# A change to a kernel

A Trainium2 kernel in raw Bass. Each change is traced through the code before it is run; then its result is given, and at the end why.

## The inputs

From the reference program:

~~~python
D_MODEL = 1024
BATCH = 1
SEQ = 512
DEPTH = 2
GRID_W = 64
CTX_LEN = 256
F32 = jnp.float32
EPS = 1e-6
NEG = -1e30
N_MOD = 9
FFN_RESIDUAL = 0.5
D_FF = 256 * math.ceil(8 * D_MODEL / 3 / 256)
HEAD_DIM = 64
A_Q_HEADS = D_MODEL // (2 * HEAD_DIM)
A_KV_HEADS = max(1, A_Q_HEADS // 4)
WINDOW = 128
BLOCK = 128
ROPE_BASE = 10000.0
R_DIM = 64
R_HEADS = D_MODEL // (2 * R_DIM)
R_CHUNK = 128
R_MIN_EXP = 5.0
A_Q_W = A_Q_HEADS * HEAD_DIM
A_KV_W = A_KV_HEADS * HEAD_DIM
R_W = R_HEADS * R_DIM
Q_WIDTHS = (A_Q_W, R_W, R_W)
KV_WIDTHS = (A_KV_W, A_KV_W, R_W, R_W)
Q_SIDE = sum(Q_WIDTHS)
IN_W = Q_SIDE + sum(KV_WIDTHS)
MIX_W = A_Q_W + R_W
HY_EMB = 33
HY_ORDER = 64
HY_SHORT = 3
HY_MAX_DECAY = math.log(1e-2) / 0.3
HY_MIN_DECAY = math.log(1e-2) / 1.5
N_EVEN = (DEPTH + 1) // 2
N_ODD = DEPTH // 2
kernel_name = 'hybrid_swa_retention_hyena_prefix_dit'
_drawn_inputs = setup_inputs
def setup_inputs(seed: int = 0) -> dict:
    key = jax.random.key(seed)
    ks = iter(jax.random.split(key, 32))
    D = D_MODEL
    def nrm(shape, s):
        return jax.random.normal(next(ks), shape, F32) * s
    expo = jnp.arange(R_HEADS, dtype=F32) + R_MIN_EXP
    decay0 = jnp.log(2.0 ** expo - 1.0)
    return {
        'x': nrm((BATCH, SEQ, D), 1.0),
        'c': nrm((BATCH, D), 1.0),
        'ctx': nrm((BATCH, CTX_LEN, D), 1.0),
        'c_ctx': nrm((D,), 1.0),
        'w_mod': nrm((DEPTH, D, N_MOD * D), 0.5 * D ** -0.5),
        'b_mod': nrm((DEPTH, N_MOD * D), 0.02),
        'norm_pre': 1.0 + nrm((DEPTH, 3, D), 0.02),
        'norm_post': 1.0 + nrm((DEPTH, 3, D), 0.02),
        'ffn_gate': nrm((DEPTH, 2, D, D_FF), D ** -0.5),
        'ffn_up': nrm((DEPTH, 2, D, D_FF), D ** -0.5),
        'ffn_down': nrm((DEPTH, 2, D_FF, D), D_FF ** -0.5),
        'mix_w_in': nrm((N_EVEN, D, IN_W), D ** -0.5),
        'attn_sink': nrm((N_EVEN, A_Q_HEADS), 0.5),
        'ret_decay': decay0 + nrm((N_EVEN, 2, R_HEADS), 0.1),
        'mix_w_out': nrm((N_EVEN, MIX_W, D), MIX_W ** -0.5),
        'hy_w_in': nrm((N_ODD, D, 3 * D), D ** -0.5),
        'hy_b_in': nrm((N_ODD, 3 * D), 0.02),
        'hy_short_w': nrm((N_ODD, HY_SHORT, 3 * D), HY_SHORT ** -0.5),
        'hy_short_b': nrm((N_ODD, 3 * D), 0.02),
        'hy_f0': nrm((N_ODD, HY_EMB, HY_ORDER), HY_EMB ** -0.5),
        'hy_fb0': nrm((N_ODD, HY_ORDER), 0.1),
        'hy_f1': nrm((N_ODD, HY_ORDER, HY_ORDER), HY_ORDER ** -0.5),
        'hy_fb1': nrm((N_ODD, HY_ORDER), 0.1),
        'hy_f2': nrm((N_ODD, HY_ORDER, HY_ORDER), HY_ORDER ** -0.5),
        'hy_fb2': nrm((N_ODD, HY_ORDER), 0.1),
        'hy_f3': nrm((N_ODD, HY_ORDER, 2 * D), 0.05 * HY_ORDER ** -0.5),
        'hy_freq': 1.0 + nrm((N_ODD, HY_ORDER), 0.02),
        'hy_bias': nrm((N_ODD, D), 1.0),
        'hy_w_out': nrm((N_ODD, D, D), D ** -0.5),
    }
def setup_inputs(seed=0):
    import zlib
    import numpy as np
    out = dict(_drawn_inputs(seed))
    spreads = {}
    factors = {'norm_pre': 3.172,
     'norm_post': 5.307,
     'attn_sink': 64.0,
     'hy_b_in': 6.024,
     'hy_short_b': 5.597,
     'hy_fb0': 4.56,
     'hy_fb1': 4.791,
     'hy_fb2': 2.941,
     'hy_freq': 8.0}
    for name, (base, spread) in spreads.items():
        noise = np.random.default_rng([zlib.crc32(name.encode()), seed]).standard_normal(out[name].shape)
        drawn = base * np.exp(spread * noise) if base else spread * noise
        out[name] = jnp.asarray(drawn.astype(out[name].dtype))
    for name, factor in factors.items():
        out[name] = (out[name] * factor).astype(out[name].dtype)
    return out
~~~

## The kernel

This version passes the check below. Parts that the changes do not touch are left out, as marked.

~~~python
from contextlib import ExitStack
import math
import numpy as np
import concourse.bass as bass
from concourse import mybir
F32 = mybir.dt.float32
F32R = mybir.dt.float32r
ALU = mybir.AluOpType
ACT = mybir.ActivationFunctionType
AX = mybir.AxisListType
P = 128
D = 1024
KT = D // P
SEQ = 512
CTX = 256
ALL = SEQ + CTX
D_FF = 2816
FT = D_FF // P
HALF_TILES = (12, 10)
HEAD = 64
HEADS = 8
EPS = 1e-6
NEG = -1e30
QK_SCALE = HEAD ** -0.5
RING = 4
BANKS = 4
IN_TILES = 22
MASK_W = 3 * P
G_LOW = -2 * P
G_W = 11 * P
HB = 256
POS_TILES = 8
HID = 64
EMB = 33
NMOD = 9
SHIFT, SCALE, GATE = range(3)
AK, AV, AQ, RV, RK, RQ, RG = [12], [13], [0, 1, 2, 3], [18, 19, 20, 21], [14, 15, 16, 17], [4, 5, 6, 7], [8, 9, 10, 11]
ORDER = AK + AV + AQ + RV + RK + RQ + RG
WITH_CTX = AK + AV + RV + RK
ROTATED = [t for t in ORDER if t in AK + AQ + RK + RQ]
VALUES = AV + RV
KEY_TILES = ALL // P
UNITS = HEADS * (SEQ // P)
ITEMS = HEADS * KEY_TILES
ZERO = 3 * P - G_LOW
LAG = 2
PAIR_ITEMS = 2 * KEY_TILES
def items_of(s):
    return range(min(ITEMS + LAG, ITEMS * s // UNITS), min(ITEMS + LAG, ITEMS * (s + 1) // UNITS))
def step_of(item):
    return next(s for s in range(2 * UNITS) if item in items_of(s))
PAIR_END = [step_of(PAIR_ITEMS * (t + 1) - 1 + LAG) for t in range(HEADS // 2)]
TABLE_AT = [step_of(KEY_TILES * h + 3) for h in range(HEADS)]
INVERTED = 3
MIX_STEPS = PAIR_END[-1] + INVERTED + 4
# ... lines 56 to 72 left out
    def __init__(self, src, blocks, cols, mods=None):
        self.src, self.blocks, self.cols, self.mods = src, blocks, cols, mods
        self.first = 0
        self.layers = ()
def build(nc, io):
    stages = []
    def stage(name, src, blocks, cols, mods=None):
        s = Stage(src, blocks, cols, mods)
        s.first = stages[-1][1].first + stages[-1][1].blocks if stages else 0
        stages.append((name, s))
        return s
    ffns = []
# ... lines 85 to 96 left out
    ffns[3][2].layers, ffns[3][3].layers = (0, 1), (2,)
# ... lines 98 to 104 left out
    def cols_of(b):
        return next(s.cols for _, s in stages if s.first <= b < s.first + s.blocks)
    with ExitStack() as ctx:
        def sb(name, shape, dt=F32):
            return ctx.enter_context(nc.sbuf_tensor(name, shape, dt))
        def sem(name):
            return ctx.enter_context(nc.semaphore(name))
        with ExitStack() as r:
            h_hi = r.enter_context(nc.sbuf_tensor("h_hi", [P, KT, SEQ], F32R))
            h_lo = r.enter_context(nc.sbuf_tensor("h_lo", [P, KT, SEQ], F32R))
# ... lines 115 to 122 left out
        gain_out = sb("gain_out", [P, 2, 3, 2, KT])
# ... lines 124 to 129 left out
        ones = sb("ones", [P, P])
        eps = sb("eps", [P, 1])
        prod = sb("prod", [P, 2, SEQ])
        square = sb("square", [P, 2, SEQ])
        sumsq = sb("sumsq", [P, SEQ])
        rms = sb("rms", [P, 4])
        rinv = sb("rinv", [P, 4])
        full = sb("full", [P, 2, SEQ])
        rinv_wide = full[:, 0, :].rearrange("p (t c) -> p t c", t=4)
        rot = sb("rot", [P, P])
        head_ones = sb("head_ones", [P, P])
        sign = sb("sign", [P, 2])
        sink = sb("sink", [P, HEADS])
# ... lines 143 to 146 left out
        filt_dram = nc.dram_tensor("filt_dram", (2, P, 3, 4, 512), F32).ap()
# ... lines 148 to 153 left out
        def rb(name, shape, dt=F32):
            return scopes[-1].enter_context(nc.sbuf_tensor(name, shape, dt))
# ... lines 156 to 210 left out
                u_f = [spectra[0], raw[:].rearrange("p b (m c) -> p (b m) c", c=512).rearrange("p (j m) c -> p j m c", j=2)]
                y_f = [spectra[1], spectra[0]]
        psum = ctx.enter_context(nc.psum_tensor("psum", [P, 8, 512], F32))
        DOWN_BANK, STAT, RBC, MODP, MODT = (4, 3), 5, 5, 6, 7
        raw_landed = [sem(f"raw_landed{i}") for i in range(RING)]
        hi_split, lo_split, block_done, result_read = map(sem, ("hi_split", "lo_split", "block_done", "result_read"))
        silu_ready, act_hi_ready, act_ready = map(sem, ("silu_ready", "act_hi_ready", "act_ready"))
# ... lines 218 to 222 left out
        square_ready, square_used = sem("square_ready"), sem("square_used")
        stat_ready, rms_ready, rinv_ready, wide_ready, rbc_ready = map(
            sem, ("stat_ready", "rms_ready", "rinv_ready", "wide_ready", "rbc_ready"))
        norm_ready, full_ready, h_hi_ready, h_ready, x_ready = map(
            sem, ("norm_ready", "full_ready", "h_hi_ready", "h_ready", "x_ready"))
        stored = sem("stored")
        side_loaded, padded, dve_step = sem("side_loaded"), sem("padded"), sem("dve_step")
# ... lines 230 to 285 left out
        LOADS = 9
# ... lines 287 to 297 left out
                def step(i, last):
                    for j in range(4):
                        load_block(first + 4 * i + j, j, first, s.src[4 * i + j])
# ... lines 301 to 325 left out
        def _(pe):
# ... lines 327 to 329 left out
            def three(out, w, cols, hi, lo, start, stop):
                slot, c = w
                pe.matmul(out, w_hi[:, slot, c:c + P], hi, start=start, stop=False)
                pe.matmul(out, w_hi[:, slot, c:c + P], lo, start=False, stop=False)
                return pe.matmul(out, w_lo[:, slot, c:c + P], hi, start=False, stop=stop)
            def mod_units(g, ks):
                for k in ks:
                    pe.wait_ge(mod_landed[k % RING], 16 * (2 * g + k // RING + 1))
                    for j in range(4):
                        ins = pe.matmul(psum[32 * j:32 * j + 32, MODP, 0:256], c_silu[:, k, :],
                                        mod_raw[:, k % RING, 256 * j:256 * j + 256],
                                        start=(k == 0), stop=(k == 7), tile_position=(0, 32 * j))
                    ins.then_inc(mod_used, 1)
            def mod_turn(g):
                pe.wait_ge(mod_row_ready, g + 1)
                for half in range(2):
                    ins = pe.transpose(psum[:, MODT, half * P:half * P + P], mod_row[:, half * P:half * P + P], ident[:, :])
                ins.then_inc(mod_turned, 1)
# ... lines 348 to 358 left out
            def gate_up(s, T):
                b0, p0, g0 = s.first, at["p"], at["group"]
                h0 = at["h"]
                def step(i, last):
                    for j in range(4):
                        pe.wait_ge(lo_split, RING + b0 + 4 * i + j + 1)
                        pe.wait_ge(result_read, p0 + 4 * i + j + 1)
                        bank = (p0 + j) % 4
                        slot = (b0 + j) % RING
                        for k in range(KT):
                            if j == 0:
                                pe.wait_ge(h_ready, h0 - KT + k + 1)
                            ins = three(psum[:, bank, 0:T], (slot, k * P), P, h_hi[:, k, 0:T], h_lo[:, k, 0:T],
                                        k == 0, k == KT - 1)
                        ins.then_inc(block_done, 1)
                        if s.mods:
                            mod_units(g0 + i, ((0, 1, 2), (3, 4, 5), (6, 7), ())[j])
                    if s.mods:
                        mod_turn(g0 + i)
                stepped(pe, s.blocks // 4, step, s.layers, hidden)
                at["p"] += s.blocks
                at["f"] += s.blocks // 2
                if s.mods:
                    at["group"] += s.blocks // 4
            def down(s, T, tiles):
                b0, p0, g0, f0 = s.first, at["p"], at["group"], at["f"] - tiles
                per = tiles // 2
                def step(i, last):
                    for dd in range(2):
                        bank = DOWN_BANK[dd]
                        if dd or not isinstance(i, int) or i:
                            pe.wait_ge(result_read, BANKS + p0 + 2 * i + dd - 1)
                        for half in range(2):
                            j = 2 * dd + half
                            slot = (b0 + j) % RING
                            pe.wait_ge(lo_split, RING + b0 + 4 * i + j + 1)
                            for t in range(per):
                                f = half * per + t
                                if dd == 0 and (f == 0 or f == tiles - 1):
                                    pe.wait_ge(act_ready, f0 + (tiles - 1 if f == 0 else tiles))
                                ins = three(psum[:, bank, 0:T], (slot, t * P), P, act_hi[:, f, 0:T], act_lo[:, f, 0:T],
                                            f == 0, f == tiles - 1)
                            ins.then_inc(block_done, 1)
                            if s.mods:
                                mod_units(g0 + i, ((0, 1, 2), (3, 4, 5), (6, 7), ())[j])
                    if s.mods:
                        mod_turn(g0 + i)
                stepped(pe, s.blocks // 4, step, s.layers, hidden)
                at["p"] += s.blocks // 2
                if s.mods:
                    at["group"] += s.blocks // 4
            def norm(T, fill=False):
                n = at["norm"]
                nt = T // P
                pe.wait_ge(square_used, KT * (n + 1))
                for t in range(nt):
                    ins = pe.matmul(psum[:, STAT, t:t + 1], sumsq[:, t * P:t * P + P], ones[:, 0:1], start=True, stop=True)
                ins.then_inc(stat_ready, 1)
                if fill:
                    mod_units(at["group"], list(range(8)))
                pe.wait_ge(wide_ready, n + 1)
                for t in range(nt):
                    ins = pe.matmul(psum[:, RBC, t * P:t * P + P], rinv_wide[:, t, :], ident[:, :], start=True, stop=True)
                ins.then_inc(rbc_ready, 1)
                at["norm"] += 1
                if fill:
                    mod_turn(at["group"])
                    at["group"] += 1
            def ffn(ss, T):
                if ss not in ffns[0:2]:
                    norm(T)
                at["h"] += KT
                gate_up(ss[0], T)
                if ss is ffns[1]:
                    norm(SEQ)
                down(ss[1], T, HALF_TILES[0])
                gate_up(ss[2], T)
                down(ss[3], T, HALF_TILES[1])
                norm(T, fill=ss is ffns[0])
            pe.wait_ge(zeroed, 3)
            pe.wait_ge(c_ready, 1)
            mod_units(0, list(range(8)))
            pe.wait_ge(loaded, 16 * LOADS)
            norm(CTX)
            mod_turn(0)
            mod_units(1, list(range(8)))
            norm(SEQ)
            mod_turn(1)
            at["group"] += 2
            ffn(ffns[0], SEQ)
            ffn(ffns[1], CTX)
            def mixer_in():
                norm(CTX)
                at["h"] += 2 * KT
                rotated = values = 0
                def after(tile):
# ... lines 455 to 554 left out
            def project(s, ready):
                for d in range(s.blocks):
                    b = s.first + d
                    pe.wait_ge(lo_split, RING + b + 1)
                    pe.wait_ge(result_read, at["p"] + 1)
                    for k in range(KT):
                        if d == 0:
                            ready(k)
                        ins = three(psum[:, at["p"] % 4, :], (b % RING, k * P), P, h_hi[:, k, :], h_lo[:, k, :],
                                    k == 0, k == KT - 1)
                    ins.then_inc(block_done, 1)
                    at["p"] += 1
            mixer_in()
            attention_retention()
            project(mix_out, lambda k: pe.wait_ge(att_out_ready, k + 1) if k < 4 else pe.wait_ge(ret_out_ready, k - 3))
            norm(SEQ)
            ffn(ffns[2], SEQ)
            ffn(ffns[3], SEQ)
            def make_filter():
                pe.wait_ge(side_loaded, 16 * 11)
                pe.wait_ge(padded, 4)
                pe.wait_ge(result_read, at["p"] + BANKS)
                pe.wait_ge(hid_ready, 3)
                for c in range(2):
                    for t in range(POS_TILES):
                        n = c * POS_TILES + t
                        if n >= 2:
                            pe.wait_ge(taps_ready, n - 1)
                        col = (D if t < 4 else 0) + c * 512
                        pe.matmul(psum[:, 6 + n % 2, :], hid[:, 0, t * P:t * P + P], f3[:, col:col + 512],
                                  start=True, stop=True).then_inc(taps_sum, 1)
                    for a in range(4):
                        n = 4 * c + a
                        pe.wait_ge(taps_ready, POS_TILES * c + 2 * a + 2)
                        if n:
                            pe.wait_ge(piece_ready, n)
                        for m in range(4):
                            for k in range(2):
                                ins = pe.matmul(psum[:, m, :], dft_f[:, k, m, :], taps[:, 2 * a + k, :], start=(k == 0), stop=(k == 1))
                        ins.then_inc(piece_sum, 1)
            def hyena():
                norm(SEQ)
                at["h"] += KT
                def turn(d):
                    pe.wait_ge(u_t_ready, d + 1)
# ... lines 600 to 643 left out
            make_filter()
            hyena()
            project(hy_out, lambda k: pe.wait_ge(g_split, k + 1))
            norm(SEQ)
            ffn(ffns[4], SEQ)
        @block.scalar
        def _(act):
            at = {"p": 0, "f": 0, "norm": 0, "xr": 0, "pre": 0}
            def split_hi(b0, i, cols):
                slot = b0 % RING
                act.wait_ge(raw_landed[slot], 16 * (i + b0 // RING + 1))
                act.wait_ge(block_done, b0 + 4 * i + 1)
                act.activation(w_hi[:, slot, 0:cols], raw[:, slot, 0:cols], ACT.Copy).then_inc(hi_split, 1)
            def ahead(s, i, rel, last):
                if last and s.first + 4 * i + rel >= total_blocks:
                    return
                cols = cols_of(s.first + 4 * i + rel) if last else s.cols
                split_hi(s.first + rel, i, cols)
# ... lines 662 to 664 left out
            def gate_up(s, T):
                b0, p0, f0 = s.first, at["p"], at["f"]
                def step(i, last):
                    for j in range(2):
                        ahead(s, i, 2 * j + 2, last)
                        ahead(s, i, 2 * j + 3, last)
                        bank = (p0 + 2 * j) % 4
                        act.wait_ge(block_done, RING + b0 + 4 * i + 2 * j + 1)
                        act.activation(silu[:, j, 0:T], psum[:, bank, 0:T], ACT.Silu).then_inc(silu_ready, 1)
                        act.wait_ge(result_read, BANKS + p0 + 4 * i + 2 * j + 2)
                        act.activation(act_hi[:, bass.ds(2 * i + j, 1), 0:T], prod[:, j:j + 1, 0:T],
                                       ACT.Copy).then_inc(act_hi_ready, 1)
                stepped(act, s.blocks // 4, step, s.layers, hidden)
                at["p"] += s.blocks
                at["f"] += s.blocks // 2
            def down(s, T, final):
                n0, p0 = KT * at["norm"], at["p"]
                def step(i, last):
                    for dd in range(2):
                        ahead(s, i, 2 * dd + 2, last)
                        ahead(s, i, 2 * dd + 3, last)
                        if final:
                            act.wait_ge(result_read, BANKS + p0 + 2 * i + dd + 1)
                            act.wait_ge(square_used, n0 + 2 * i + dd - 1)
                            act.activation(square[:, dd:dd + 1, 0:T], y[:, bass.ds(2 * i + dd, 1), 0:T],
                                           ACT.Square).then_inc(square_ready, 1)
                stepped(act, s.blocks // 4, step, s.layers, hidden)
                at["p"] += s.blocks // 2
            def copy_piece(n):
                act.wait_ge(piece_sum, n + 1)
                if n >= 2:
                    act.wait_ge(filt_ready, 3 * ((n - 1) // 4) + (n - 1) % 4)
                act.activation(piece[:, n % 2], psum[:, 0:4, :], ACT.Copy).then_inc(piece_ready, 1)
            def square_x(src, T, base, piece_at=()):
                n0 = KT * at["norm"]
                for d in range(KT):
                    if base is not None:
                        act.wait_ge(x_ready, base + d + 1)
                    if n0 + d >= 2:
                        act.wait_ge(square_used, n0 + d - 1)
                    act.activation(square[:, d % 2, 0:T], src[:, d, 0:T], ACT.Square).then_inc(square_ready, 1)
                    if d in piece_at:
                        copy_piece(piece_at.index(d))
            def norm(T):
                n = at["norm"]
                act.wait_ge(stat_ready, n + 1)
                act.activation(rms[:, 0:T // P], psum[:, STAT, 0:T // P], ACT.Sqrt, bias=eps[:, 0:1],
                               scale=1.0 / D).then_inc(rms_ready, 1)
                at["norm"] += 1
            def adaln_in(T, layer, i, who, hi):
                c0 = KT * at["pre"]
                for d in range(KT):
                    act.wait_ge(norm_ready, c0 + d + 1)
                    if d >= 2:
                        act.wait_ge(h_ready, c0 + d - 1)
                    act.activation(full[:, d % 2, 0:T], prod[:, d % 2, 0:T], ACT.Identity,
                                   bias=mod[:, layer, 3 * i, who, d:d + 1],
                                   scale=gain_in[:, layer, i, who, d:d + 1]).then_inc(full_ready, 1)
                    act.wait_ge(full_ready, c0 + d + 1)
                    act.activation(hi[:, d, 0:T], full[:, d % 2, 0:T], ACT.Copy).then_inc(h_hi_ready, 1)
                at["pre"] += 1
            def ffn(ss, T, layer, i, who, src, chain):
                if ss not in ffns[0:2]:
                    norm(T)
                if ss is not ffns[1]:
                    adaln_in(T, layer, i, who, h_hi)
                gate_up(ss[0], T)
                if ss is ffns[1]:
                    norm(SEQ)
                down(ss[1], T, False)
                gate_up(ss[2], T)
                down(ss[3], T, True)
                norm(T)
                if ss is ffns[0]:
                    adaln_in(CTX, 0, 0, 1, h_hi)
                if chain:
                    square_x(src, T, at["xr"], (3, 7) if ss is ffns[3] else ())
                at["xr"] += KT
# ... lines 743 to 761 left out
            def split_ahead(b):
                if b + 2 < total_blocks:
                    split_hi(b + 2, 0, cols_of(b + 2))
# ... lines 765 to 837 left out
                def ret_out(t):
                    act.wait_ge(oval_ready, t + 1)
                    act.activation(h_hi[:, 4 + t, :], full[:, 0, :], ACT.Copy).then_inc(ret_hi_ready, 1)
# ... lines 841 to 860 left out
                        ret_out(PAIR_END.index(s - INVERTED - 2))
            def project(s):
                n0, p0 = KT * at["norm"], at["p"]
                for d in range(KT):
                    split_ahead(s.first + d)
                    act.wait_ge(result_read, BANKS + p0 + d + 1)
                    act.wait_ge(square_used, n0 + d - 1)
                    act.activation(square[:, d % 2, :], y[:, d, :], ACT.Square).then_inc(square_ready, 1)
                at["p"] += KT
            mixer_in()
# ... lines 871 to 877 left out
            def make_filter():
                for n in range(2, 8):
                    copy_piece(n)
# ... lines 881 to 933 left out
        def _(dve):
# ... lines 935 to 940 left out
            def split_lo(b0, i, cols):
                slot = b0 % RING
                dve.wait_ge(hi_split, b0 + 4 * i + 1)
                ins = dve.tensor_tensor(w_lo[:, slot, 0:cols], raw[:, slot, 0:cols], w_hi[:, slot, 0:cols].bitcast(F32),
                                        ALU.subtract)
                ins.then_inc(lo_split, 1)
            def ahead(s, i, rel, last):
                if last and s.first + 4 * i + rel >= total_blocks:
                    return
                cols = cols_of(s.first + 4 * i + rel) if last else s.cols
                split_lo(s.first + rel, i, cols)
            def mod_copy(g):
                dve.wait_ge(mod_used, RING + 8 * g + 8)
                dve.tensor_copy(mod_row[:, :], psum[:, MODP, 0:256]).then_inc(mod_row_ready, 1)
            def mod_finish(g, layer, v):
                dve.wait_ge(mod_turned, g + 1)
                turned = psum[:, MODT, 0:256].rearrange("p (h j c) -> p c j h", h=2, j=4)
                for who in range(2):
                    dst = mod[:, layer, bass.ds(v, 1), who, :].rearrange("p o (j h) -> p (o j) h", h=2)
                    bias = b_mod[:, layer, bass.ds(v, 1), :].rearrange("p o (j h) -> p (o j) h", h=2)
                    ins = dve.tensor_tensor(dst, turned[:, who], bias, ALU.add)
                ins.then_inc(mod_ready, 1)
# ... lines 963 to 970 left out
            def make_filter(c):
                for d in range(3):
                    n = 4 * c + d + 1
                    dve.wait_ge(piece_ready, n + 1)
                    if c:
                        dve.wait_ge(filt_stored[d], 16)
                    new, old = piece[:, n % 2], piece[:, (n - 1) % 2]
                    dve.scalar_tensor_tensor(filt[:, d, 0:2, :], old[:, 2:4, :], sign[:, 1:2], new[:, 0:2, :], ALU.mult, ALU.add)
                    dve.scalar_tensor_tensor(filt[:, d, 2:4, :], old[:, 0:2, :], sign[:, 0:1], new[:, 2:4, :], ALU.mult,
                                             ALU.add).then_inc(filt_ready, 1)
            def gain_pre(layer, i):
                dve.wait_ge(mod_ready, at["group"])
                for who in range(2):
                    ins = dve.scalar_tensor_tensor(gain_in[:, layer, i, who, :], mod[:, layer, 3 * i + SCALE, who, :], 1.0,
                                                   g_pre[:, layer, i, :], ALU.add, ALU.mult)
                ins.then_inc(dve_step, 1)
            def gain_post(layer, i, w):
                dve.wait_ge(mod_ready, at["group"])
                for who in range(2):
                    ins = dve.scalar_tensor_tensor(gain_out[:, layer, i, who, :], mod[:, layer, 3 * i + GATE, who, :], w,
                                                   g_post[:, layer, i, :], ALU.mult, ALU.mult)
                ins.then_inc(dve_step, 1)
# ... lines 993 to 1008 left out
            def gate_up(s, T):
                b0, p0, f0, g0 = s.first, at["p"], at["f"], at["group"]
                def step(i, last):
                    for j in range(2):
                        ahead(s, i, 2 * j + 2, last)
                        ahead(s, i, 2 * j + 3, last)
                        if s.mods and j == 1:
                            mod_copy(g0 + i)
                        bank = (p0 + 2 * j + 1) % 4
                        dve.wait_ge(block_done, RING + b0 + 4 * i + 2 * j + 2)
                        dve.wait_ge(silu_ready, f0 + 2 * i + j + 1)
                        ins = dve.tensor_tensor(prod[:, j, 0:T], psum[:, bank, 0:T], silu[:, j, 0:T], ALU.mult)
                        ins.then_inc(result_read, 2)
                        dve.wait_ge(act_hi_ready, f0 + 2 * i + j + 1)
                        dve.wait_ge(result_read, BANKS + p0 + 4 * i + 2 * j + 2)
                        fl = bass.ds(2 * i + j, 1)
                        dve.tensor_tensor(act_lo[:, fl, 0:T], prod[:, j:j + 1, 0:T], act_hi[:, fl, 0:T].bitcast(F32),
                                          ALU.subtract).then_inc(act_ready, 1)
                    if s.mods:
                        mod_finish(g0 + i, s.mods[0], s.mods[1] + i)
                stepped(dve, s.blocks // 4, step, s.layers, hidden)
                at["p"] += s.blocks
                at["f"] += s.blocks // 2
                if s.mods:
                    at["group"] += s.blocks // 4
            def add_square(n, T, d):
                dve.wait_ge(square_ready, n + 1)
                if d is not None and d == 0:
                    dve.tensor_copy(sumsq[:, 0:T], square[:, 0, 0:T]).then_inc(square_used, 1)
                    return
                dve.wait_ge(square_used, n)
                dve.tensor_tensor(sumsq[:, 0:T], sumsq[:, 0:T], square[:, d % 2, 0:T], ALU.add).then_inc(square_used, 1)
            def down(s, T, final):
                b0, p0, g0, n0 = s.first, at["p"], at["group"], KT * at["norm"]
                if final:
                    dve.memset(sumsq[:, 0:T], 0.0).then_inc(zeroed, 1)
                    at["z"] = at["z"] + 1
                    dve.wait_ge(zeroed, at["z"])
                def step(i, last):
                    for dd in range(2):
                        ahead(s, i, 2 * dd + 2, last)
                        ahead(s, i, 2 * dd + 3, last)
                        if s.mods and dd == 1:
                            mod_copy(g0 + i)
                        bank = DOWN_BANK[dd]
                        dve.wait_ge(block_done, RING + b0 + 4 * i + 2 * dd + 2)
                        dst = y[:, bass.ds(2 * i + dd, 1), 0:T]
                        src = psum[:, bank:bank + 1, 0:T]
                        if not final:
                            dve.tensor_copy(dst, src).then_inc(result_read, 1)
                        else:
                            ins = dve.tensor_tensor(dst, src, dst, ALU.add)
                            ins.then_inc(result_read, 1)
                            n = n0 + 2 * i + dd
                            dve.wait_ge(square_ready, n + 1)
                            dve.wait_ge(square_used, n)
                            dve.tensor_tensor(sumsq[:, 0:T], sumsq[:, 0:T], square[:, dd, 0:T],
                                              ALU.add).then_inc(square_used, 1)
                    if s.mods:
                        mod_finish(g0 + i, s.mods[0], s.mods[1] + i)
                stepped(dve, s.blocks // 4, step, s.layers, hidden)
                at["p"] += s.blocks // 2
                if s.mods:
                    at["group"] += s.blocks // 4
            def norm(T):
                n = at["norm"]
                nt = T // P
                dve.wait_ge(rms_ready, n + 1)
                dve.reciprocal(rinv[:, 0:nt], rms[:, 0:nt]).then_inc(rinv_ready, 1)
                dve.wait_ge(rinv_ready, n + 1)
                for t in range(nt):
                    ins = dve.tensor_scalar(rinv_wide[:, t, :], ones[:, :], rinv[:, t:t + 1], None, ALU.mult)
                ins.then_inc(wide_ready, 1)
                dve.wait_ge(rbc_ready, n + 1)
                at["norm"] += 1
            def adaln_in(src, T, hi, lo, rinv_all=None):
                c0 = KT * at["pre"]
                if rinv_all is None:
                    rinv_all = psum[:, RBC, 0:T]
                for d in range(KT + 1):
                    if d < KT:
                        dve.tensor_tensor(prod[:, d % 2, 0:T], src[:, d, 0:T], rinv_all, ALU.mult).then_inc(norm_ready, 1)
                    if d >= 1:
                        e = d - 1
                        dve.wait_ge(h_hi_ready, c0 + e + 1)
                        dve.tensor_tensor(lo[:, e, 0:T], full[:, e % 2, 0:T], hi[:, e, 0:T].bitcast(F32),
                                          ALU.subtract).then_inc(h_ready, 1)
                at["pre"] += 1
            def adaln_out(dst, T, layer, i, who, chain):
                n0 = KT * at["norm"]
                for d in range(KT + 1):
                    if d < KT:
                        dve.tensor_tensor(full[:, d % 2, 0:T], y[:, d, 0:T], psum[:, RBC, 0:T],
                                          ALU.mult).then_inc(dve_step, 1)
                        at["step"] += 1
                        dve.wait_ge(dve_step, at["step"])
                        dve.scalar_tensor_tensor(dst[:, d, 0:T], full[:, d % 2, 0:T],
                                                 gain_out[:, layer, i, who, d:d + 1], dst[:, d, 0:T],
                                                 ALU.mult, ALU.add).then_inc(x_ready, 1)
                    if d >= 1 and chain:
                        add_square(n0 + d - 1, T, d - 1)
                at["xr"] += KT
            def ffn(ss, T, layer, i, who, src, chain):
                if ss is not ffns[1]:
                    gain_pre(layer, i)
                    at["step"] += 1
                    dve.wait_ge(dve_step, at["step"])
                if ss not in ffns[0:2]:
                    norm(T)
                if ss is not ffns[1]:
                    adaln_in(src, T, h_hi, h_lo)
                gate_up(ss[0], T)
                if ss is ffns[1]:
                    norm(SEQ)
                    seq(dve.tensor_copy(kept_rinv[:, :], psum[:, RBC, :]))
                down(ss[1], T, False)
                gate_up(ss[2], T)
                down(ss[3], T, True)
                norm(T)
                if ss is ffns[0]:
                    dve.wait_ge(act_ready, at["f"])
                    adaln_in(cx, CTX, h_hi, h_lo, kept_rinv[:, 0:CTX])
                    mod_copy(at["group"])
                if ss is ffns[3]:
                    make_taps(0)
                gain_post(layer, i, 0.5)
                at["step"] += 1
                dve.wait_ge(dve_step, at["step"])
                adaln_out(src, T, layer, i, who, chain)
                if ss is ffns[0]:
                    mod_finish(at["group"], 0, 8)
                    at["group"] += 1
            def seq(ins):
                ins.then_inc(dve_step, 1)
                at["step"] += 1
                dve.wait_ge(dve_step, at["step"])
            for d in range(KT):
                add_square(d, CTX, d)
            norm(CTX)
            seq(dve.tensor_copy(kept_rinv[:, 0:CTX], psum[:, RBC, 0:CTX]))
            mod_copy(0)
            for d in range(KT):
                add_square(KT + d, SEQ, d)
            dve.wait_ge(loaded, 16 * LOADS)
            mod_finish(0, 0, 0)
            mod_copy(1)
            norm(SEQ)
            mod_finish(1, 0, 1)
            at["group"] += 2
            for b in range(2):
                split_lo(b, 0, 1024)
            ffn(ffns[0], SEQ, 0, 0, 0, x, True)
            ffn(ffns[1], CTX, 0, 0, 1, cx, True)
            def split_ahead(b):
                if b + 2 < total_blocks:
                    split_lo(b + 2, 0, cols_of(b + 2))
# ... lines 1165 to 1301 left out
                def ret_out(t):
                    dve.wait_ge(ret_hi_ready, t + 1)
                    dve.tensor_tensor(h_lo[:, 4 + t, :], full[:, 0, :], h_hi[:, 4 + t, :].bitcast(F32),
                                      ALU.subtract).then_inc(ret_out_ready, 1)
# ... lines 1306 to 1324 left out
            def project(s):
                n0, b0 = KT * at["norm"], s.first
                seq(dve.memset(sumsq[:, :], 0.0))
                for d in range(KT):
                    split_ahead(b0 + d)
                    dve.wait_ge(block_done, RING + b0 + d + 1)
                    dve.tensor_copy(y[:, d, :], psum[:, at["p"] % 4, :]).then_inc(result_read, 1)
                    at["p"] += 1
                    dve.wait_ge(square_ready, n0 + d + 1)
                    dve.wait_ge(square_used, n0 + d)
                    dve.tensor_tensor(sumsq[:, :], sumsq[:, :], square[:, d % 2, :], ALU.add).then_inc(square_used, 1)
            def mixer_post(layer):
                norm(SEQ)
                gain_post(layer, 1, 1.0)
                at["step"] += 1
                dve.wait_ge(dve_step, at["step"])
                adaln_out(x, SEQ, layer, 1, 0, True)
            mixer_in()
            attention_retention()
            project(mix_out)
            mixer_post(0)
            ffn(ffns[2], SEQ, 0, 2, 0, x, True)
            ffn(ffns[3], SEQ, 1, 0, 0, x, True)
            def hyena():
                gain_pre(1, 1)
                at["step"] += 1
                dve.wait_ge(dve_step, at["step"])
                norm(SEQ)
                for d in range(3):
# ... lines 1354 to 1399 left out
            hyena()
            project(hy_out)
            mixer_post(1)
            ffn(ffns[4], SEQ, 1, 2, 0, x, False)
        @block.gpsimd
        def _(pool):
            def load_mods(layer):
# ... lines 1407 to 1477 left out
def constants():
# ... lines 1479 to 1498 left out
    for n, ang in enumerate((ang_a, ang_r)):
        rope[:, 2 * n] = np.tile(np.cos(ang).T, (4, 1))
        rope[:, 2 * n + 1] = np.tile(np.sin(ang).T, (4, 1))
# ... lines 1502 to 1511 left out
    at = np.abs(lag)
    L = SEQ
# ... lines 1514 to 1531 left out
def tiles(w):
    K, M = w.shape
# ... lines 1534 to 1570 left out
def kernel(**inputs):
# ... lines 1572 to 1575 left out
    io = {k: nc.dram_tensor(f"in_{k}", v.shape, mybir.dt.from_np(v.dtype), kind="ExternalInput").ap()
          for k, v in arrays.items()}
    io["out"] = nc.dram_tensor("out", (P, KT, SEQ), F32, kind="ExternalOutput").ap()
# ... lines 1579 to 1583 left out
~~~

## The check

Each version is built for the chip and then run in the instruction-level simulator with its race detector on. The run must end, and the outputs must be finite and agree with the reference within bounds. A version can fail by a data race, a semaphore race, a deadlock, NaN or inf, wrong values, a read of memory that it has not written, or a refusal by the build. The simulator fills memory that was never written with NaN and refuses most reads of bytes that still belong to an earlier tile.

## Change 1, to the kernel above

~~~diff
--- before.py
+++ after.py
@@ -136,6 +136,7 @@
         rinv = sb("rinv", [P, 4])
         full = sb("full", [P, 2, SEQ])
         rinv_wide = full[:, 0, :].rearrange("p (t c) -> p t c", t=4)
+        warm = sb("warm", [P, 1])
         rot = sb("rot", [P, P])
         head_ones = sb("head_ones", [P, P])
         sign = sb("sign", [P, 2])
@@ -211,7 +212,7 @@
                 u_f = [spectra[0], raw[:].rearrange("p b (m c) -> p (b m) c", c=512).rearrange("p (j m) c -> p j m c", j=2)]
                 y_f = [spectra[1], spectra[0]]
         psum = ctx.enter_context(nc.psum_tensor("psum", [P, 8, 512], F32))
-        DOWN_BANK, STAT, RBC, MODP, MODT = (4, 3), 5, 5, 6, 7
+        DOWN_BANK, STAT, RBC, MODP, MODT = (4, 3), 4, 5, 6, 7
         raw_landed = [sem(f"raw_landed{i}") for i in range(RING)]
         hi_split, lo_split, block_done, result_read = map(sem, ("hi_split", "lo_split", "block_done", "result_read"))
         silu_ready, act_hi_ready, act_ready = map(sem, ("silu_ready", "act_hi_ready", "act_ready"))
@@ -360,14 +361,26 @@
                 b0, p0, g0 = s.first, at["p"], at["group"]
                 h0 = at["h"]
                 def step(i, last):
-                    for j in range(4):
+                    paired = not last and isinstance(i, int)
+                    if paired:
+                        for j in range(2):
+                            pe.wait_ge(lo_split, RING + b0 + j + 1)
+                            pe.wait_ge(result_read, p0 + j + 1)
+                        for k in range(KT):
+                            pe.wait_ge(h_ready, h0 - KT + k + 1)
+                            for j in range(2):
+                                ins = three(psum[:, (p0 + j) % 4, 0:T], ((b0 + j) % RING, k * P), P, h_hi[:, k, 0:T], h_lo[:, k, 0:T],
+                                            k == 0, k == KT - 1)
+                                if k == KT - 1:
+                                    ins.then_inc(block_done, 1)
+                        if s.mods:
+                            mod_units(g0, range(6))
+                    for j in range(2 if paired else 0, 4):
                         pe.wait_ge(lo_split, RING + b0 + 4 * i + j + 1)
                         pe.wait_ge(result_read, p0 + 4 * i + j + 1)
                         bank = (p0 + j) % 4
                         slot = (b0 + j) % RING
                         for k in range(KT):
-                            if j == 0:
-                                pe.wait_ge(h_ready, h0 - KT + k + 1)
                             ins = three(psum[:, bank, 0:T], (slot, k * P), P, h_hi[:, k, 0:T], h_lo[:, k, 0:T],
                                         k == 0, k == KT - 1)
                         ins.then_inc(block_done, 1)
@@ -407,15 +420,25 @@
                 at["p"] += s.blocks // 2
                 if s.mods:
                     at["group"] += s.blocks // 4
-            def norm(T, fill=False):
+            def stat(src, T, first, last):
+                for t in range(T // P):
+                    ins = pe.matmul(psum[:, STAT, t:t + 1], src[:, t * P:t * P + P], ones[:, 0:1], start=first and t == 0,
+                                    stop=last and t == T // P - 1)
+                return ins
+            def norm(T, tiles, fill=()):
                 n = at["norm"]
                 nt = T // P
-                pe.wait_ge(square_used, KT * (n + 1))
-                for t in range(nt):
-                    ins = pe.matmul(psum[:, STAT, t:t + 1], sumsq[:, t * P:t * P + P], ones[:, 0:1], start=True, stop=True)
-                ins.then_inc(stat_ready, 1)
+                if tiles:
+                    for d in range(KT):
+                        pe.wait_ge(square_ready, KT * n + d + 1)
+                        stat(square[:, d % 2, :], T, d == 0, d == KT - 1).then_inc(square_used, 1)
+                else:
+                    pe.wait_ge(square_used, KT * n + KT - 1)
+                    stat(sumsq, T, True, False)
+                    pe.wait_ge(square_ready, KT * n + KT)
+                    stat(square[:, 1, :], T, False, True).then_inc(square_used, 1)
                 if fill:
-                    mod_units(at["group"], list(range(8)))
+                    mod_units(at["group"], fill)
                 pe.wait_ge(wide_ready, n + 1)
                 for t in range(nt):
                     ins = pe.matmul(psum[:, RBC, t * P:t * P + P], rinv_wide[:, t, :], ident[:, :], start=True, stop=True)
@@ -426,29 +449,28 @@
                     at["group"] += 1
             def ffn(ss, T):
                 if ss not in ffns[0:2]:
-                    norm(T)
+                    norm(T, True)
                 at["h"] += KT
                 gate_up(ss[0], T)
                 if ss is ffns[1]:
-                    norm(SEQ)
+                    norm(SEQ, True)
                 down(ss[1], T, HALF_TILES[0])
                 gate_up(ss[2], T)
                 down(ss[3], T, HALF_TILES[1])
-                norm(T, fill=ss is ffns[0])
+                norm(T, False, range(8) if ss is ffns[0] else ())
             pe.wait_ge(zeroed, 3)
             pe.wait_ge(c_ready, 1)
             mod_units(0, list(range(8)))
             pe.wait_ge(loaded, 16 * LOADS)
-            norm(CTX)
+            norm(CTX, False)
             mod_turn(0)
-            mod_units(1, list(range(8)))
-            norm(SEQ)
-            mod_turn(1)
-            at["group"] += 2
+            at["group"] = 1
+            mod_units(1, range(4))
+            norm(SEQ, False, range(4, 8))
             ffn(ffns[0], SEQ)
             ffn(ffns[1], CTX)
             def mixer_in():
-                norm(CTX)
+                norm(CTX, True)
                 at["h"] += 2 * KT
                 rotated = values = 0
                 def after(tile):
@@ -567,7 +589,7 @@
             mixer_in()
             attention_retention()
             project(mix_out, lambda k: pe.wait_ge(att_out_ready, k + 1) if k < 4 else pe.wait_ge(ret_out_ready, k - 3))
-            norm(SEQ)
+            norm(SEQ, False)
             ffn(ffns[2], SEQ)
             ffn(ffns[3], SEQ)
             def make_filter():
@@ -593,7 +615,7 @@
                                 ins = pe.matmul(psum[:, m, :], dft_f[:, k, m, :], taps[:, 2 * a + k, :], start=(k == 0), stop=(k == 1))
                         ins.then_inc(piece_sum, 1)
             def hyena():
-                norm(SEQ)
+                norm(SEQ, False)
                 at["h"] += KT
                 def turn(d):
                     pe.wait_ge(u_t_ready, d + 1)
@@ -644,7 +666,7 @@
             make_filter()
             hyena()
             project(hy_out, lambda k: pe.wait_ge(g_split, k + 1))
-            norm(SEQ)
+            norm(SEQ, False)
             ffn(ffns[4], SEQ)
         @block.scalar
         def _(act):
@@ -677,12 +699,16 @@
                 stepped(act, s.blocks // 4, step, s.layers, hidden)
                 at["p"] += s.blocks
                 at["f"] += s.blocks // 2
+            def warm_root():
+                act.activation(warm[:, :], eps[:, :], ACT.Sqrt)
             def down(s, T, final):
                 n0, p0 = KT * at["norm"], at["p"]
                 def step(i, last):
                     for dd in range(2):
                         ahead(s, i, 2 * dd + 2, last)
                         ahead(s, i, 2 * dd + 3, last)
+                        if final and last and dd == 0:
+                            warm_root()
                         if final:
                             act.wait_ge(result_read, BANKS + p0 + 2 * i + dd + 1)
                             act.wait_ge(square_used, n0 + 2 * i + dd - 1)
@@ -707,7 +733,7 @@
                         copy_piece(piece_at.index(d))
             def norm(T):
                 n = at["norm"]
-                act.wait_ge(stat_ready, n + 1)
+                act.wait_ge(square_used, KT * (n + 1))
                 act.activation(rms[:, 0:T // P], psum[:, STAT, 0:T // P], ACT.Sqrt, bias=eps[:, 0:1],
                                scale=1.0 / D).then_inc(rms_ready, 1)
                 at["norm"] += 1
@@ -861,6 +887,7 @@
                         ret_out(PAIR_END.index(s - INVERTED - 2))
             def project(s):
                 n0, p0 = KT * at["norm"], at["p"]
+                warm_root()
                 for d in range(KT):
                     split_ahead(s.first + d)
                     act.wait_ge(result_read, BANKS + p0 + d + 1)
@@ -1033,7 +1060,7 @@
                     at["group"] += s.blocks // 4
             def add_square(n, T, d):
                 dve.wait_ge(square_ready, n + 1)
-                if d is not None and d == 0:
+                if d == 0:
                     dve.tensor_copy(sumsq[:, 0:T], square[:, 0, 0:T]).then_inc(square_used, 1)
                     return
                 dve.wait_ge(square_used, n)
@@ -1060,6 +1087,8 @@
                             ins = dve.tensor_tensor(dst, src, dst, ALU.add)
                             ins.then_inc(result_read, 1)
                             n = n0 + 2 * i + dd
+                            if last and dd:
+                                continue
                             dve.wait_ge(square_ready, n + 1)
                             dve.wait_ge(square_used, n)
                             dve.tensor_tensor(sumsq[:, 0:T], sumsq[:, 0:T], square[:, dd, 0:T],
@@ -1076,9 +1105,7 @@
                 dve.wait_ge(rms_ready, n + 1)
                 dve.reciprocal(rinv[:, 0:nt], rms[:, 0:nt]).then_inc(rinv_ready, 1)
                 dve.wait_ge(rinv_ready, n + 1)
-                for t in range(nt):
-                    ins = dve.tensor_scalar(rinv_wide[:, t, :], ones[:, :], rinv[:, t:t + 1], None, ALU.mult)
-                ins.then_inc(wide_ready, 1)
+                dve.tensor_copy(rinv_wide[:, 0:nt, :], rinv[:, 0:nt].unsqueeze(2).to_broadcast([P, nt, P])).then_inc(wide_ready, 1)
                 dve.wait_ge(rbc_ready, n + 1)
                 at["norm"] += 1
             def adaln_in(src, T, hi, lo, rinv_all=None):
@@ -1094,21 +1121,25 @@
                         dve.tensor_tensor(lo[:, e, 0:T], full[:, e % 2, 0:T], hi[:, e, 0:T].bitcast(F32),
                                           ALU.subtract).then_inc(h_ready, 1)
                 at["pre"] += 1
-            def adaln_out(dst, T, layer, i, who, chain):
-                n0 = KT * at["norm"]
+            def adaln_out(dst, T, layer, i, who, add):
+                n0, s0, xr = KT * at["norm"], at["step"], at["xr"]
+                hold = [full[:, 0, 0:T], full[:, 1, 0:T], prod[:, 0, 0:T]]
                 for d in range(KT + 1):
                     if d < KT:
-                        dve.tensor_tensor(full[:, d % 2, 0:T], y[:, d, 0:T], psum[:, RBC, 0:T],
-                                          ALU.mult).then_inc(dve_step, 1)
-                        at["step"] += 1
-                        dve.wait_ge(dve_step, at["step"])
-                        dve.scalar_tensor_tensor(dst[:, d, 0:T], full[:, d % 2, 0:T],
-                                                 gain_out[:, layer, i, who, d:d + 1], dst[:, d, 0:T],
+                        if d >= 3:
+                            dve.wait_ge(x_ready, xr + d - 2)
+                        dve.tensor_tensor(hold[d % 3], y[:, d, 0:T], psum[:, RBC, 0:T], ALU.mult).then_inc(dve_step, 1)
+                    if d:
+                        e = d - 1
+                        dve.wait_ge(dve_step, s0 + e + 1)
+                        dve.scalar_tensor_tensor(dst[:, e, 0:T], hold[e % 3],
+                                                 gain_out[:, layer, i, who, e:e + 1], dst[:, e, 0:T],
                                                  ALU.mult, ALU.add).then_inc(x_ready, 1)
-                    if d >= 1 and chain:
-                        add_square(n0 + d - 1, T, d - 1)
+                        if add and e:
+                            add_square(n0 + e - 1, T, e - 1)
+                at["step"] += KT
                 at["xr"] += KT
-            def ffn(ss, T, layer, i, who, src, chain):
+            def ffn(ss, T, layer, i, who, src):
                 if ss is not ffns[1]:
                     gain_pre(layer, i)
                     at["step"] += 1
@@ -1134,7 +1165,7 @@
                 gain_post(layer, i, 0.5)
                 at["step"] += 1
                 dve.wait_ge(dve_step, at["step"])
-                adaln_out(src, T, layer, i, who, chain)
+                adaln_out(src, T, layer, i, who, ss is ffns[3])
                 if ss is ffns[0]:
                     mod_finish(at["group"], 0, 8)
                     at["group"] += 1
@@ -1142,23 +1173,23 @@
                 ins.then_inc(dve_step, 1)
                 at["step"] += 1
                 dve.wait_ge(dve_step, at["step"])
-            for d in range(KT):
+            for d in range(KT - 1):
                 add_square(d, CTX, d)
             norm(CTX)
             seq(dve.tensor_copy(kept_rinv[:, 0:CTX], psum[:, RBC, 0:CTX]))
             mod_copy(0)
-            for d in range(KT):
+            for d in range(KT - 1):
                 add_square(KT + d, SEQ, d)
             dve.wait_ge(loaded, 16 * LOADS)
             mod_finish(0, 0, 0)
+            norm(SEQ)
             mod_copy(1)
-            norm(SEQ)
             mod_finish(1, 0, 1)
             at["group"] += 2
             for b in range(2):
                 split_lo(b, 0, 1024)
-            ffn(ffns[0], SEQ, 0, 0, 0, x, True)
-            ffn(ffns[1], CTX, 0, 0, 1, cx, True)
+            ffn(ffns[0], SEQ, 0, 0, 0, x)
+            ffn(ffns[1], CTX, 0, 0, 1, cx)
             def split_ahead(b):
                 if b + 2 < total_blocks:
                     split_lo(b + 2, 0, cols_of(b + 2))
@@ -1330,6 +1361,8 @@
                     dve.wait_ge(block_done, RING + b0 + d + 1)
                     dve.tensor_copy(y[:, d, :], psum[:, at["p"] % 4, :]).then_inc(result_read, 1)
                     at["p"] += 1
+                    if d == KT - 1:
+                        continue
                     dve.wait_ge(square_ready, n0 + d + 1)
                     dve.wait_ge(square_used, n0 + d)
                     dve.tensor_tensor(sumsq[:, :], sumsq[:, :], square[:, d % 2, :], ALU.add).then_inc(square_used, 1)
@@ -1338,13 +1371,13 @@
                 gain_post(layer, 1, 1.0)
                 at["step"] += 1
                 dve.wait_ge(dve_step, at["step"])
-                adaln_out(x, SEQ, layer, 1, 0, True)
+                adaln_out(x, SEQ, layer, 1, 0, False)
             mixer_in()
             attention_retention()
             project(mix_out)
             mixer_post(0)
-            ffn(ffns[2], SEQ, 0, 2, 0, x, True)
-            ffn(ffns[3], SEQ, 1, 0, 0, x, True)
+            ffn(ffns[2], SEQ, 0, 2, 0, x)
+            ffn(ffns[3], SEQ, 1, 0, 0, x)
             def hyena():
                 gain_pre(1, 1)
                 at["step"] += 1
@@ -1400,7 +1433,7 @@
             hyena()
             project(hy_out)
             mixer_post(1)
-            ffn(ffns[4], SEQ, 1, 2, 0, x, False)
+            ffn(ffns[4], SEQ, 1, 2, 0, x)
         @block.gpsimd
         def _(pool):
             def load_mods(layer):
~~~

### Trace

1. The hunks in order.
- `warm` is a new [P,1] buffer.
- `STAT` moves from bank 5 to bank 4.
- PE `gate_up` does blocks 0 and 1 paired when `not last and isinstance(i, int)`, and the `h_ready` waits move there.
- `stat` is new. `norm` takes `tiles` and `fill`; PE now waits on `square_ready` and increments `square_used`, and `stat_ready` is no longer used.
- The PE calls pass True or False, and the start-up order of `mod_units` and `mod_turn` changes.
- ACT gets `warm_root` in final `down` and in `project`; its `norm` waits on `square_used`.
- DVE `add_square` has a simpler test; `down` and `project` skip the last add; `norm` uses one broadcast copy.
- DVE `adaln_out` is pipelined over three holders, and its adds run only for `ffns[3]`. `ffn` loses `chain`, start-up adds 7 tiles, and `mod_copy(1)` comes after `norm(SEQ)`.

2. `warm` and `warm_root`. The write goes to `warm[:, :]`, which nothing printed reads, and the source `eps` is the bias that `norm` already used. 4 bytes per partition need no sum.

3. Bank 4 holds both `STAT` and `DOWN_BANK[0]`. Could a statistic overwrite a `down` result?
- In final `down` the last `dd=0` result (d=6) is read by DVE before its add, and that add raises `square_used` to KT*n+7.
- PE waits `pe.wait_ge(square_used, KT * n + KT - 1)` before it writes bank 4. The d=7 result lies in bank 3.
- The next `down` comes after PE has waited on `wide_ready`, which follows `rms_ready`, so ACT has read bank 4. That closes the printed uses.

4. Accumulation flags. `start=first and t == 0` clears the written-bits over the whole 2 KiB bank for the quadrants written, as the Trainium skill's page on PSUM states. Columns 1 to 3 then find clear bits and overwrite, and later d values accumulate in all columns. For SEQ with tiles, d=0 gives one start, and d=1 to 7 add. Values are right.

5. Paired `gate_up`. At i=0, j=0 and 1 use banks (p0)%4 and (p0+1)%4 and slots b0%4 and (b0+1)%4, two separate banks, so their open groups do not clear each other. `mod_units(g0, range(6))` replaces k 0 to 5, and j=2 then gives 6 and 7. How `stepped` peels its steps is left out; the `h_ready` waits rest on step 0 having an integer i.

6. Start-up counts, n=0, CTX.
- DVE adds d=0 to 6: `square_used`=7. PE reads `sumsq`, waits `square_ready` 8, reads `square[:, 1]`, and increments: 8. ACT waits 8.
- n=1, SEQ: 15 by DVE, 16 by PE; ACT waits 16.
- `at["group"] = 1`, `mod_units(1, range(4))`, then fill 4 to 7 gives all 8 units. `mod_turn(1)` waits `mod_row_ready` 2, which DVE raises after `norm(SEQ)`. PE has by then raised `rbc_ready`, so there is no cycle. The group becomes 2, as on DVE.

7. `ffns[0]`, n=2. `norm(T, False, range(8))`: DVE adds 7 (23), PE the eighth (24). DVE skips with `if last and dd: continue`. ACT `norm` passes at 24, and its `at["norm"]` becomes 3.

8. DVE `adaln_out`. `hold` cycles over full 0, full 1 and prod 0. At d=3, `x_ready` must be xr+1, so holder 0 has been read; at d=7 it must be xr+5, covering e=4, which used the same holder 1. `dve_step` goes s0+1 to s0+8, and `at["step"] += KT` agrees. For `ffns[3]`, e=1 to 7 adds squares 0 to 6, seven in all, matching `norm(SEQ, False)` in hyena.

9. The squares of x after `ffns[0]`. Who consumes them now?
- `adaln_out(src, T, layer, i, who, ss is ffns[3])` has add False here, so DVE increments `square_used` zero times.
- The consumer is PE `norm(SEQ, True)` with n=3, which stands after `gate_up(ss[0], T)` in `ffns[1]`.
- ACT's producer is `square_x` at the end of `ffns[0]`. ACT's own call is in a left-out line, but the former DVE call passed `chain` True and waited for eight squares before `ffns[1]` began on DVE. The unchanged ACT code must therefore make them before its `ffns[1]` `gate_up`.

10. Running ACT. n0 = KT*3 = 24. d=0: no `square_used` wait, `square_ready` 25. d=1: 26. d=2: `if n0 + d >= 2: act.wait_ge(square_used, n0 + d - 1)` asks for 25. The value is 24. The d=2 `x_ready` arrives from DVE, so this is the binding wait.

11. Running PE meanwhile. After `ffns[0]` it enters `gate_up` of `ffns[1]`. `ahead` splits rel 2 to 5 of each step, so the final step of the previous `down` has split only b0 and b0+1 of this stage. PE does blocks 0 and 1. For j=2 it waits `pe.wait_ge(lo_split, RING + b0 + 4 * i + j + 1)`, that is RING+b0+3. `split_lo` of b0+2 waits `hi_split` b0+3.

12. Can block b0+2 be split elsewhere? Its `split_hi` is `ahead(s, 0, 2, last)` inside ACT `gate_up` of `ffns[1]`, after `square_x` in ACT's program. ACT waits for PE's increment 25, which PE issues only after all its `gate_up` blocks; PE waits for b0+2. DVE, once past `adaln_out`, waits on `hi_split` for the same block. Gpsimd's unseen lines are not shown to touch `square_used`, and the former exact count of eight per norm came from DVE alone.

13. The other tile norms. In `ffns[3]` and `mixer_in`, PE reaches `norm(T, True)` straight after the preceding norm, so ACT's squares are consumed. Only the `ffns[1]` norm has a `gate_up` before it.

14. Weighing. Start-up and `ffns[0]` count through without a fault on the printed lines. At the head of `ffns[1]` ACT, PE and DVE wait in a ring on every schedule, because each wait precedes the needed increment in the same engine's program. The forecast is a hang.

Verdict before the run: it deadlocks (chance of passing: 4 in 100).

### Result

The version deadlocked.

~~~text
DeadlockException: Deadlock detected!
simulate(): machine quiescent with 8 timeline(s) still parked — deadlock:
  Core 0: ACT waits for PE, PE waits for DVE, DVE waits for ACT.
  The program has branches, so an instruction said to be still to come may never run.
  Core 0: ACT is stuck at I-11825 (Activation, kernel.py:731): square_used (Sem126) is 24 and must be >= 25. PE I-3424 (Matmult, kernel.py:425) would add 1, but comes 261 instructions after I-3136, where PE is stuck; 87 more instructions would add to it.
  Core 0: PE is stuck at I-3136 (EventSemaphore, just before kernel.py:333): lo_split (Sem105) is 82 and must be >= 83. DVE I-15115 (TensorTensor, kernel.py:971) would add 1, but DVE is stuck at it; 251 more instructions would add to it.
  Core 0: DVE is stuck at I-15115 (TensorTensor, kernel.py:971): hi_split (Sem104) is 78 and must be >= 79. ACT I-11844 (Activation, kernel.py:678) would add 1, but comes 12 instructions after I-11825, where ACT is stuck; 251 more instructions would add to it.
  Core 0: PL is stuck at I-18629 (DMACopy, kernel.py:1446): x_ready (Sem136) is 8 and must be >= 16. DVE I-15512 (TensorScalarPtr, kernel.py:1135) would add 1, but comes 181 instructions after I-15115, where DVE is stuck; 47 more instructions would add to it.
  Core 0: SP is stuck at I-18894 (FusedRegOps, just before kernel.py:296): lo_split (Sem105) is 82 and must be >= 83. DVE I-15115 (TensorTensor, kernel.py:971) would add 1, but DVE is stuck at it; 251 more instructions w
~~~

## Trying a fix

Steps 9 to 12 found this ring. ACT's wait for `square_used` 25 is step 10's, PE's for `lo_split` 83 is step 11's, and DVE's for `hi_split` 79 is step 12's. DVE must therefore supply the early increments, as it already does for `ffns[3]`.

~~~diff
--- before.py
+++ after.py
@@ -454,5 +454,5 @@
                 gate_up(ss[0], T)
                 if ss is ffns[1]:
-                    norm(SEQ, True)
+                    norm(SEQ, False)
                 down(ss[1], T, HALF_TILES[0])
                 gate_up(ss[2], T)
@@ -1166,5 +1166,5 @@
                 at["step"] += 1
                 dve.wait_ge(dve_step, at["step"])
-                adaln_out(src, T, layer, i, who, ss is ffns[3])
+                adaln_out(src, T, layer, i, who, ss is ffns[0] or ss is ffns[3])
                 if ss is ffns[0]:
                     mod_finish(at["group"], 0, 8)
~~~

DVE adds squares 0 to 6, taking `square_used` from 24 to 31. ACT's last square waits only for 30, so ACT reaches its splits; PE later adds the eighth count, 32. `sumsq` stays untouched until PE has read it, because DVE's `memset` follows the norm. The count risk is small. Later mixer and hyena lines never ran, and a race or wrong value hidden there weighs more. Chance of passing: 80 in 100.

The patched version deadlocked.

~~~text
DeadlockException: Deadlock detected!
simulate(): machine quiescent with 7 timeline(s) still parked — deadlock:
  Core 0: ACT waits for PE, PE waits for DVE, DVE waits for ACT.
  The program has branches, so an instruction said to be still to come may never run.
  Core 0: ACT is stuck at I-11813 (EventSemaphore, just before kernel.py:678): square_used (Sem126) is 31 and must be >= 32. PE I-3429 (Matmult, kernel.py:425) would add 1, but comes 265 instructions after I-3136, where PE is stuck; 80 more instructions would add to it.
  Core 0: PE is stuck at I-3136 (EventSemaphore, just before kernel.py:333): lo_split (Sem105) is 82 and must be >= 83. DVE I-15105 (TensorTensor, kernel.py:971) would add 1, but DVE is stuck at it; 251 more instructions would add to it.
[cut]
~~~

### A second try, on top of the first

The cause was right, but the patch fell short. DVE's seven adds carried `square_used` from 24 to 31, and ACT passed all of `square_x`. ACT now waits for 32 just before the activation of `split_hi`. The printed `split_hi` and `gate_up` hold no such wait, so it likely stands in a left-out line. The 32nd count was PE's eighth, after `gate_up`. PE still needs `lo_split` 83 there, and DVE, whose own wait is cut off, stands at the split that gives it. DVE must give all eight counts here, as before the change, and PE sum `sumsq` alone. ACT's `norm` could then pass its 32 before PE has written `STAT`, so PE's statistic has to be signalled on the idle `stat_ready`.

~~~diff
--- before.py
+++ after.py
@@ -433,4 +433,7 @@
                         pe.wait_ge(square_ready, KT * n + d + 1)
                         stat(square[:, d % 2, :], T, d == 0, d == KT - 1).then_inc(square_used, 1)
+                elif tiles is None:
+                    pe.wait_ge(square_used, KT * (n + 1))
+                    stat(sumsq, T, True, True).then_inc(stat_ready, 1)
                 else:
                     pe.wait_ge(square_used, KT * n + KT - 1)
@@ -454,5 +457,5 @@
                 gate_up(ss[0], T)
                 if ss is ffns[1]:
-                    norm(SEQ, False)
+                    norm(SEQ, None)
                 down(ss[1], T, HALF_TILES[0])
                 gate_up(ss[2], T)
@@ -757,4 +760,5 @@
                 gate_up(ss[0], T)
                 if ss is ffns[1]:
+                    act.wait_ge(stat_ready, 1)
                     norm(SEQ)
                 down(ss[1], T, False)
@@ -1138,4 +1142,6 @@
                         if add and e:
                             add_square(n0 + e - 1, T, e - 1)
+                if add == KT:
+                    add_square(n0 + KT - 1, T, KT - 1)
                 at["step"] += KT
                 at["xr"] += KT
@@ -1166,5 +1172,5 @@
                 at["step"] += 1
                 dve.wait_ge(dve_step, at["step"])
-                adaln_out(src, T, layer, i, who, ss is ffns[0] or ss is ffns[3])
+                adaln_out(src, T, layer, i, who, KT if ss is ffns[0] else KT - 1 if ss is ffns[3] else 0)
                 if ss is ffns[0]:
                     mod_finish(at["group"], 0, 8)
~~~

ACT's eighth square waits for 30, which DVE's sixth add gives; DVE then reaches 32 without PE, so ACT can split and the ring opens. `stat_ready` rises once, after PE's last statistic, and ACT waits for 1 there alone. Later norms keep their counts of eight. A hidden wait like this one, at the mixer or hyena, or a race there, is the remaining risk. Chance of passing: 77 in 100.

The patched version passed the check.

The run confirms that DVE's eight counts open the ring with ACT's statistic wait in place; the patched version was not run on a chip. It cures the fault, giving up PE's share of this one sum. The second try's wait in a left-out line is a guess, and the `stat_ready` hunk was not tested alone. The first try's "so ACT reaches its splits" was false: its run stopped ACT at a wait for 32 before the next split. "DVE must" in both tries is too strong: PE's statistic could also stand before `gate_up` (not run).

## Why change 1 failed

The deciding rule comes from the code: a wait can never be met when the increment it needs stands, in the incrementing engine's program, behind a wait that cannot be met until the waiter has passed. In the passing kernel, DVE's `adaln_out` with `chain` True consumed all eight squares before `ffns[1]`, so no count hung on PE's `gate_up`. A chip would hang too (not run).

The trace in hindsight. The cause was right; steps 9 to 12 decide it.

Step 10 is false in "d=0: no `square_used` wait": n0+d is 24, so `if n0 + d >= 2` holds and d=0 waits for 23, d=1 for 24. Both are met, so d=2 remains the first that blocks.

Step 13 names `ffns[3]` and `mixer_in` but leaves out `ffns[2]` and `ffns[4]`, which also call `norm(T, True)`.

Step 5 rested on the unseen `stepped`, and step 9 inferred ACT's left-out call. The first result settles the call: ACT is stuck in `square_x`. The trace could not see that ACT waits for all eight counts before its next split; the first try showed that, and seven counts from DVE were too few.

To carry over. When a buffer's consumer moves to another engine or to a later point in a program, check whether the producer, blocked on any wait for that consumer's count, still owes work that the new consumer waits for first.
